# A change to a kernel

A Trainium2 kernel in raw Bass. Each change is traced through the code before it is run; then its result is given, and at the end why.

## The inputs

From the reference program:

~~~python
D_MODEL = 1024
BATCH = 1
SEQ = 256
DEPTH = 2
GRID_W = 64
CTX_LEN = 256
N_MIXERS = 3
MOD_CHUNKS = 6
NORM_EPS = 1e-6
SGU_CHUNK = 128
SGU_WIDTH = 2 * D_MODEL
SGU_GROUPS = 8
SGU_GROUP_DIM = SGU_WIDTH // SGU_GROUPS
POOL_WINDOWS = (2, 4, 8, 16)
POOL_WIDTH = D_MODEL
POOL_GROUPS = len(POOL_WINDOWS)
POOL_GROUP_DIM = POOL_WIDTH // POOL_GROUPS
HEAD_DIM = 128
N_Q_HEADS = D_MODEL // HEAD_DIM
N_KV_HEADS = 2
Q_PER_KV = N_Q_HEADS // N_KV_HEADS
AXIS_DIM = HEAD_DIM // 2
ROPE_THETA = 10000.0
ATTN_BLOCK = 128
PEER_HEADS = 8
PEER_KEYS = 128
PEER_EXPERTS = PEER_KEYS * PEER_KEYS
PEER_TOPK = 16
PEER_QDIM = 256
PEER_HALF = PEER_QDIM // 2
PEER_CHUNK = 128
kernel_name = 'hybrid_diffusion_sgu_pool_gqa_peer'
_drawn_inputs = setup_inputs
def setup_inputs(seed: int = 0) -> dict:
    key = jax.random.key(seed)
    ks = iter(jax.random.split(key, 32))
    def nrm(shape, scale):
        return jax.random.normal(next(ks), shape, jnp.float32) * scale
    d = D_MODEL
    n_sgu = len(range(0, DEPTH, N_MIXERS))
    n_pool = len(range(1, DEPTH, N_MIXERS))
    n_attn = len(range(2, DEPTH, N_MIXERS))
    qkv_w = (N_Q_HEADS + 2 * N_KV_HEADS) * HEAD_DIM
    return {
        'x': nrm((BATCH, SEQ, d), 1.0),
        'c': nrm((BATCH, d), 1.0),
        'ctx': nrm((BATCH, CTX_LEN, d), 1.0),
        'c_ctx': nrm((d,), 1.0),
        'ada_w': nrm((DEPTH, d, MOD_CHUNKS * d), 0.5 * d ** -0.5),
        'ada_b': nrm((DEPTH, MOD_CHUNKS * d), 0.02),
        'norm1_g': 1.0 + nrm((DEPTH, d), 0.05),
        'norm2_g': 1.0 + nrm((DEPTH, d), 0.05),
        'sgu_w_in': nrm((n_sgu, d, 2 * SGU_WIDTH), d ** -0.5),
        'sgu_v_gain': 1.0 + nrm((n_sgu, SGU_WIDTH), 0.05),
        'sgu_w_s': nrm((n_sgu, SGU_GROUPS, SGU_CHUNK, SGU_CHUNK), SGU_CHUNK ** -0.5),
        'sgu_b_s': 1.0 + nrm((n_sgu, SGU_GROUPS, SGU_CHUNK), 0.05),
        'sgu_w_out': nrm((n_sgu, SGU_WIDTH, d), SGU_WIDTH ** -0.5),
        'pool_w_in': nrm((n_pool, d, POOL_WIDTH), d ** -0.5),
        'pool_w_grp': nrm((n_pool, POOL_GROUPS, POOL_GROUP_DIM, POOL_GROUP_DIM), POOL_GROUP_DIM ** -0.5),
        'pool_scale': 1.0 + nrm((n_pool, POOL_WIDTH), 0.05),
        'pool_w_out': nrm((n_pool, POOL_WIDTH, d), POOL_WIDTH ** -0.5),
        'attn_w_qkv': nrm((n_attn, d, qkv_w), d ** -0.5),
        'attn_q_gain': 1.0 + nrm((n_attn, HEAD_DIM), 0.05),
        'attn_k_gain': 1.0 + nrm((n_attn, HEAD_DIM), 0.05),
        'attn_w_o': nrm((n_attn, N_Q_HEADS * HEAD_DIM, d), (N_Q_HEADS * HEAD_DIM) ** -0.5),
        'peer_w_q': nrm((DEPTH, d, PEER_HEADS * PEER_QDIM), d ** -0.5),
        'peer_k1': nrm((DEPTH, PEER_HEADS, PEER_KEYS, PEER_HALF), PEER_HALF ** -0.5),
        'peer_k2': nrm((DEPTH, PEER_HEADS, PEER_KEYS, PEER_HALF), PEER_HALF ** -0.5),
        'peer_u': nrm((DEPTH, PEER_EXPERTS, d), d ** -0.5),
        'peer_v': nrm((DEPTH, PEER_EXPERTS, d), PEER_HEADS ** -0.5),
        'final_gain': 1.0 + nrm((d,), 0.05),
    }
def setup_inputs(seed=0):
    import zlib
    import numpy as np
    out = dict(_drawn_inputs(seed))
    spreads = {}
    factors = {'norm2_g': 2.966, 'sgu_v_gain': 4.01, 'sgu_b_s': 4.168, 'pool_scale': 4.04}
    for name, (base, spread) in spreads.items():
        noise = np.random.default_rng([zlib.crc32(name.encode()), seed]).standard_normal(out[name].shape)
        drawn = base * np.exp(spread * noise) if base else spread * noise
        out[name] = __import__('jax').numpy.asarray(drawn.astype(out[name].dtype))
    for name, factor in factors.items():
        out[name] = (out[name] * factor).astype(out[name].dtype)
    return out
~~~

## The kernel

This version passes the check below. Parts that the changes do not touch are left out, as marked.

~~~python
from contextlib import ExitStack
import concourse.bass as bass
import numpy as np
from concourse import mybir
P = 128
D = 1024
KT = D // P
T = 256
TT = T // P
LAYERS = 2
CHUNKS = 6
EPS = 1e-6
SGU_W = 2048
SGU_FT = SGU_W // P
# ... lines 15 to 22 left out
RAW = 4
BANKS = 4
HALF = 512
# ... lines 26 to 32 left out
BASE = {}
# ... lines 34 to 37 left out
def build(nc, xt_d, c_d, ada_d, adab_d, n1_d, n2_d, fg_d, w_in_d, vg_d, ws_d, bs_d, w_out_d, p_in_d, p_grp_d,
# ... lines 39 to 43 left out
    stream_dram = {("w_v", 0): w_in_d[SGU_FT:2 * SGU_FT], ("w_u", 0): w_in_d[0:SGU_FT], ("w_out", 0): w_out_d,
                   ("p_in", 1): p_in_d, ("p_out", 1): p_out_d}
    for layer in range(LAYERS):
# ... lines 47 to 50 left out
    with ctx:
        def sb(name, shape, dt=fp32, at=None):
            return (at or ctx).enter_context(nc.sbuf_tensor(name, shape, dt))
        def sem(name):
            return ctx.enter_context(nc.semaphore(name))
        XT = sb("XT", [P, KT, T])
        with ExitStack() as one:
            raw = [sb(f"raw{s}", [P, KT * P], at=one) for s in range(RAW)]
        wL = [sb(f"wL{s}", [P, KT * P], f32r) for s in range(RAW)]
        wH = [sb(f"wH{s}", [P, KT * P], f32r) for s in range(RAW)]
# ... lines 61 to 64 left out
        hH, hL = hX[:, :, 0, :], hX[:, :, 1, :]
# ... lines 66 to 83 left out
        adab = sb("adab", [P, LAYERS * CHUNKS * KT])
        n1 = sb("n1", [P, LAYERS * KT])
# ... lines 86 to 90 left out
        gs = sb("gs", [P, 5, KT])
# ... lines 92 to 94 left out
        tick = sb("tick", [P, 8])
# ... lines 96 to 100 left out
        cond = sb("cond", [P, D])
        selG = sb("selG", [P, T, 2, 2], fp16)
        with ExitStack() as mix:
            UV = sb("UV", [P, 32, T], at=mix)
# ... lines 105 to 107 left out
            sq = sb("sq", [P, KT, T], at=mix)
            hf = sb("hf", [P, KT, T], at=mix)
            bs = sb("bs", [P, SGU_G, P], at=mix)
            ws = sb("ws", [P, SGU_G, P], at=mix)
            keys = sb("keys", [P, 2, HEADS, KEYS], at=mix)
            Z = sb("Z", [P, KT, PAD + T + PAD], at=mix)
        with ExitStack() as sp_:
            sb("under_spare", [P, 72 * T], at=sp_)
            spare = sb("spare", [P, KT * P], at=sp_)
        with ExitStack() as ad:
            ada_f = [sb(f"ada_f{x}", [P, D], at=ad) for x in range(16)]
        with ExitStack() as ad:
            sb("under_ada_m", [P, 112 * T], at=ad)
            ada_m = [sb(f"ada_m{x}", [P, D], at=ad) for x in range(4)]
        with ExitStack() as ad:
            sb("under_ada_u", [P, 112 * T], at=ad)
            ada_u = [sb(f"ada_u{x}", [P, D], at=ad) for x in range(2)]
        with ExitStack() as ad:
            ada_v = [sb(f"ada_v{x}", [P, D], at=ad) for x in range(4)]
        with ExitStack() as tk:
            sb("under_topk", [P, 80 * T], at=tk)
            S = sb("S", [P, TT, 2 * HEADS, KEYS], at=tk)
# ... lines 130 to 145 left out
        ring = [ctx.enter_context(nc.psum_tensor(f"ring{b}", [P, 512], fp32)) for b in range(BANKS)]
        O = [ctx.enter_context(nc.psum_tensor(f"O{b}", [P, 512], fp32)) for b in range(2)]
# ... lines 148 to 163 left out
        s_acc = sem("s_acc")
# ... lines 165 to 168 left out
        s_raw = [sem(f"s_raw{x}") for x in range(RAW)]
        s_h = sem("s_h")
        s_l0 = sem("s_l0")
        s_l1 = sem("s_l1")
        s_low = sem("s_low")
        s_low_p = sem("s_low_p")
        s_pe = sem("s_pe")
        s_bank_a = sem("s_bank_a")
        s_bank_v = sem("s_bank_v")
        s_res = sem("s_res")
        s_sq = sem("s_sq")
        s_ms = sem("s_ms")
        s_std = sem("s_std")
# ... lines 182 to 187 stand in the diff
        s_hin = sem("s_hin")
        s_vc = sem("s_vc")
        s_ssq = sem("s_ssq")
        s_vstd = sem("s_vstd")
        s_vn = sem("s_vn")
# ... lines 193 to 222 left out
        def score_bank(b, tt):
            return O[2 * (b % 2) + tt]
        def wide_before(layer, t):
            return layer * WIDE_TILES + t - NARROW
        def modcol(layer, chunk, j=0, n=KT):
            at = (layer * CHUNKS + chunk) * KT + j
            return mod[:, at:at + n]
        wsn = sq[:, :, :].rearrange("p a b -> p (a b)").rearrange("p (c n) -> p c n", c=TT)
# ... lines 231 to 233 left out
        bias_loads = [(adab[:, :], adab_d), (n1[:, :], n1_d)]
        small_loads = [(n2[:, :], n2_d), (fg[:, :], fg_d), (vg[:, :], vg_d), (ps[:, :], ps_d), (bs[:, :, :], bs_d),
                       (ws[:, :, :], ws_d)]
        BIAS, SMALL = 16 * len(bias_loads), 16 * len(small_loads)
        NORMS = 2 * LAYERS + 1
        ADA_FRONT, ADA_U0, ADA_V0, ADA_U1 = 2 * KT, 5 * KT, 6 * KT, 11 * KT
# ... lines 240 to 246 stand in the diff
        W_V, W_U, W_OUT = BASE["w_v", 0], BASE["w_u", 0], BASE["w_out", 0]
        ACT_EVACS = 32
        QUERY_NARROW, QUERY_WIDE = 3, 13
        ACT_PER_LAYER = QUERY_NARROW + EXP_TILES
        SEARCH = BAND
# ... lines 252 to 268 left out
        @block.sync
        def _(sp):
            def load(src, base, i, s, first=False):
                if not first:
# ... lines 273 to 285 stand in the diff
            sp.dma_start(csT[:, :], c_d).then_inc(s_first, 16)
# ... lines 287 to 310 stand in the diff
            sp.dma_start(keys[:, 0], k1_d[0]).then_inc(s_keys, 16)
# ... lines 312 to 318 stand in the diff
                src, base = stream_dram[name, layer], BASE[name, layer]
                done = 0
                if name == "w_q":
                    for s in range(4):
                        load(src, base, 0, s)
                    if layer == 0:
                        sp.wait_ge(s_mixed, SGU_FT)
                    else:
                        sp.wait_ge(s_pooled, PG)
                    sp.wait_ge(s_raw[0], 4 * base + 16)
                    sp.dma_start(spare[:, :], src[4]).then_inc(s_raw[0], 16)
                    for s in range(1, 4):
                        load(src, base, 1, s)
                    done = 8
                if name == "u":
                    with sp.Fori(0, BAND // 4) as i:
                        for s in range(4):
                            load(src, base, i, s)
                    for k in range(KT):
                        for s in range(4):
                            load(src, base, BAND // 4 + k, s)
                        if k == 0:
                            sp.wait_ge(s_sel, layer + 1)
                        load_ada(ada_u, ADA_U[layer] + k)
                    done = BAND + 4 * KT
                if (name, layer) == ("v", 0):
                    with sp.Fori(0, V_LO // 4) as i:
                        for s in range(4):
                            load(src, base, i, s)
# ... lines 348 to 353 left out
                with sp.Fori(done // 4, tiles // 4) as i:
                    for s in range(4):
                        load(src, base, i, s)
            for p in range(4):
                sp.wait_ge(s_hf, p + 1)
                sp.dma_start(out_d[:, 2 * p:2 * p + 2, :], hf[:, 2 * p:2 * p + 2, :]).then_inc(s_out, 16)
            sp.wait_ge(s_out, 64)
        @block.gpsimd
        def _(pool):
            pool.memset(ident[:, :], 0.0).then_inc(s_const, 1)
            pool.memset(mean_w[:, :], 1.0 / D).then_inc(s_const, 1)
# ... lines 365 to 367 left out
            pool.wait_ge(s_const, 4)
            pool.affine_select(out=ident[:, :], in_=ident[:, :], compare_op=ALU.not_equal, fill=1.0, base=0,
                               pattern=[[-1, P]], channel_multiplier=1).then_inc(s_const, 1)
            def low_second(base, i, s, n=1, place=None):
# ... lines 372 to 377 stand in the diff
            def front_low(t):
                pool.wait_ge(s_h, t + 1)
                for at in (0, HALF):
                    nc.gpsimd.tensor_tensor(wL[t % RAW][:, at:at + HALF], raw[t % RAW][:, at:at + HALF],
                                            wH[t % RAW][:, at:at + HALF].bitcast(fp32), ALU.subtract).then_inc(s_first_l, 1)
            def low_whole(base, i, s):
                pool.wait_ge(s_h, 4 * i + (base + s + 1))
                nc.gpsimd.tensor_tensor(wL[s % RAW][:, :], raw[s % RAW][:, :], wH[s % RAW][:, :].bitcast(fp32),
                                        ALU.subtract).then_inc(s_low_p, 1)
            for layer in range(LAYERS):
                base, end = (0, BASE["p_in", 1])[layer], BASE["u", layer]
# ... lines 389 to 397 stand in the diff
                else:
                    for s in range(4):
                        low_second(base, 0, s)
                    pool.wait_ge(s_l1, BASE["w_q", 1] - HALVES[1])
                for t in range(16):
                    low_second(BASE["w_q", layer], 0, t, place=spare if t == 4 else None)
# ... lines 404 to 406 left out
                if layer == 0:
                    pool.wait_ge(s_h, BASE["p_in", 1] + 3)
                    pool.wait_ge(s_acc, ADA_U1)
                    pool.dma_start(UV[:, 0:8, :], p_grp_d).then_inc(s_late, 16)
                    pool.wait_ge(s_pe, BASE["v", 0] + 116)
                    pool.dma_start(keys[:, 0], k1_d[1]).then_inc(s_late, 16)
                    pool.dma_start(keys[:, 1], k2_d[1]).then_inc(s_late, 16)
        @block.scalar
        def _(act):
            def split_high(base, i, s, place=None):
                act.wait_ge(s_raw[s % RAW], 16 * i + (base + s) // 4 * 16 + 16)
                nc.scalar.activation(wH[s % RAW][:, :], (place or raw[s % RAW])[:, :], ACT.Copy).then_inc(s_h, 1)
            def ahead(base, i, s):
                split_high(base, i, s + 3)
            def square(j):
                return nc.scalar.activation(sq[:, j, :], XT[:, j, :], ACT.Square).then_inc(s_sq, 1)
            def root(n):
                for tt in range(TT):
                    act.wait_ge(s_ms, TT * n + tt + 1)
                    nc.scalar.activation(std[:, tt:tt + 1], O[tt][:, 0:1], ACT.Sqrt, bias=eps[:, :]).then_inc(s_std, 1)
            def high_h(n, k):
                act.wait_ge(s_xn, KT * n + k + 1)
                nc.scalar.activation(hH[:, k, :], sq[:, k, :], ACT.Identity,
                                     bias=modcol(n // 2, 3 * (n % 2), k, 1)).then_inc(s_hH, 1)
            def norm(n):
                root(n)
                if n % 2:
                    split_high(BASE["w_q", n // 2], 0, 2)
# ... lines 435 to 437 left out
            def gated_high(f, count):
                act.wait_ge(s_gf, count)
                nc.scalar.activation(gH[:, f, :], UV[:, SGU_FT + f, :], ACT.Copy).then_inc(s_gH, 1)
            def warm():
                nc.scalar.activation(tick[:, 6:7], eps[:, :], ACT.Gelu)
            def warm_root():
                nc.scalar.activation(tick[:, 6:7], eps[:, :], ACT.Sqrt)
            for dst, src in bias_loads:
                act.dma_start(dst, src).then_inc(s_bias, 16)
# ... lines 447 to 450 left out
            for x in range(2):
                act.wait_ge(s_row, x + 1)
                nc.scalar.activation(cond[:, x * HALF:x * HALF + HALF], O[2 + x][:, :], ACT.Copy).then_inc(s_cond, 1)
            act.wait_ge(s_x, 16)
            for j in range(KT):
                square(j)
# ... lines 457 to 471 stand in the diff
                if layer == 0:
                    def tokens_out(g):
                        act.wait_ge(s_pe, (10, 11, 12, 16)[g])
                        for c in range(TT):
                            nc.scalar.activation(vtok[:, c, g * HALF:g * HALF + HALF], gate_bank(g, c)[:, :], ACT.Gelu)\
                                .then_inc(s_bank_a, 2)
                    def tokens_squared(g):
                        for c in range(TT):
                            act.wait_ge(s_bank_a, 4 + 4 * g + 2 * c + 2)
# ... lines 481 to 504 stand in the diff
                            gated_high(f, f + 1)
                    gated_high(14, 15)
                    ahead(W_OUT, 0, 0)
                    gated_high(15, 16)
                    act.wait_ge(s_small, SMALL)
                    act.wait_ge(s_sv, SGU_FT)
                    for x in range(2):
                        nc.scalar.activation(O[2 + x][:, :], cond[:, x * HALF:x * HALF + HALF], ACT.Copy).then_inc(s_filled, 1)
                    for j in range(KT):
                        for kk in range(2):
                            if 0 < 2 * j + kk < 15:
                                ahead(W_OUT, j // 2, 2 * (j % 2) + kk)
# ... lines 517 to 523 left out
                else:
# ... lines 525 to 530 left out
                    def tile_out(j):
                        act.wait_ge(s_pe, base + j + 1)
# ... lines 533 to 574 left out
                for t in range(16):
                    if t == 1:
                        act.wait_ge(s_pe, BASE["w_q", layer] + 1)
# ... lines 578 to 580 left out
                    act.wait_ge(s_pe, BASE["w_q", layer] + t + 1)
                    if t < QUERY_NARROW:
                        nc.scalar.activation(UV[:, t, :], ring[t % 4][:, 0:T], ACT.Copy).then_inc(s_bank_a, 1)
                    else:
                        nc.scalar.activation(UV[:, t, :], ring[t % 4][:, T:2 * T], ACT.Copy).then_inc(s_query, 1)
# ... lines 586 to 595 left out
                def search_experts(lo, hi, first=False):
                    with act.Fori(lo // 4, hi // 4) as i:
                        for s in range(4):
# ... lines 599 to 604 left out
                            act.wait_ge(s_pe, 4 * i + (BASE["u", layer] + s + 1))
# ... lines 606 to 611 left out
                for t in range(40, 44):
# ... lines 613 to 616 left out
                    act.wait_ge(s_pe, BASE["u", layer] + t + 1)
                    nc.scalar.activation(R[:, t, :], ring[t % 4][:, T:2 * T], ACT.Copy).then_inc(s_hl, 1)
# ... lines 619 to 627 left out
                def wide_experts(lo, hi):
                    with act.Fori(lo // 4, hi // 4) as i:
                        for s in range(4):
# ... lines 631 to 633 left out
                            act.wait_ge(s_pe, 4 * i + (BASE["u", layer] + BAND + s + 1))
# ... lines 635 to 640 left out
                act.wait_ge(s_acc, ADA_U[layer] + KT)
                wide_experts(104 - BAND, BAND - 4)
                def split_gated(i, s, first=False):
                    if not first:
                        act.wait_ge(s_pe, 4 * i + (BASE["v", layer] + s - 3))
                    nc.scalar.activation(gateH[s % 4][:, :], R[:, ds(4 * i + s, 1), :].rearrange("p a t -> p (a t)"),
                                         ACT.Copy).then_inc(s_gH2, 1)
                last = BAND // 4 - 1
                for s in range(4):
# ... lines 650 to 656 left out
                    act.wait_ge(s_pe, BASE["u", layer] + BAND + 4 * last + s + 1)
                    nc.scalar.activation(R[:, BAND + 4 * last + s, :], ring[s][:, T:2 * T], ACT.Copy).then_inc(s_hl, 1)
# ... lines 659 to 661 left out
                def ahead_gated(i, s):
                    split_gated(i, s + 3)
                    split_high(base, i, s + 3)
                split_gated(0, 2, first=True)
# ... lines 666 to 670 left out
                for s in (1, 2, 3):
                    split_high(base, last, s + 3)
                    if s == 1:
                        act.wait_ge(s_gated, NGRP * (2 * layer + 2))
                    split_gated(last, s + 3)
                with act.Fori(last + 1, 31) as i:
                    for s in range(4):
                        ahead_gated(i, s)
# ... lines 679 to 691 stand in the diff
                norm(2 * layer + 2)
        @block.vector
        def _(dve):
            steps = [0]
            def step(ins):
                steps[0] += 1
                ins.then_inc(s_vstep, 1)
                return steps[0]
            def after(n):
                dve.wait_ge(s_vstep, n)
            def low_first(base, i, s, n=1, place=None):
                width = D if base < W_OUT and base + 4 * i + s < W_OUT else HALF
# ... lines 704 to 712 stand in the diff
                                        ALU.subtract).then_inc(s_l0, 4)
            def low_tile(base, i, s):
                dve.wait_ge(s_h, 4 * i + (base + s + 1))
                nc.vector.tensor_tensor(wL[s % RAW][:, :], raw[s % RAW][:, :], wH[s % RAW][:, :].bitcast(fp32),
                                        ALU.subtract).then_inc(s_low, 1)
            def ahead(base, i, s):
                low_first(base, i, s + 2)
            def ahead_whole(base, i, s):
                low_tile(base, i, s + 2)
            def add_ada(tile, at):
                nc.vector.scalar_tensor_tensor(tile[:, :], tile[:, :], 1.0, cond[:, :], ALU.mult, ALU.mult,
                                               accum_out=mod[:, at:at + 1]).then_inc(s_acc, 1)
            def add_ada_psum(tile, at):
                both = O23[:, :]
                nc.vector.scalar_tensor_tensor(tile[:, :], tile[:, :], 1.0, both, ALU.mult, ALU.mult,
                                               accum_out=mod[:, at:at + 1]).then_inc(s_acc, 1)
# ... lines 729 to 731 left out
            def ada_tile(place, m, psum=False):
                dve.wait_ge(s_ada[m % 4], 16 * ((m - ADA_FRONT) // 4 + 1))
                (add_ada_psum if psum else add_ada)(place[m % len(place)], m)
            def modulations(lo_chunk, hi_chunk, norms, unit=None):
                lo, hi = lo_chunk * KT, hi_chunk * KT
                dve.wait_ge(s_acc, hi)
                last = step(nc.vector.tensor_tensor(mod[:, lo:hi], mod[:, lo:hi], adab[:, lo:hi], ALU.add))
# ... lines 739 to 741 left out
                for m in norms:
                    gain = (n1, n2)[m % 2]
                    last = step(nc.vector.scalar_tensor_tensor(gs[:, m, :], modcol(m // 2, 3 * (m % 2) + 1), 1.0,
# ... lines 745 to 749 left out
            def scaled(n, k):
                nc.vector.scalar_tensor_tensor(sq[:, k, :], XT[:, k, :], gs[:, n, k:k + 1], O[2][:, 0:T], ALU.mult,
                                               ALU.mult).then_inc(s_xn, 1)
            def low_h(n, k):
                dve.wait_ge(s_hH, KT * n + k + 1)
                nc.vector.scalar_tensor_tensor(hL[:, k, :], sq[:, k, :], modcol(n // 2, 3 * (n % 2), k, 1),
                                               hH[:, k, :].bitcast(fp32), ALU.add, ALU.subtract).then_inc(s_hin, 1)
            def norm(n):
                inverse_root(n)
                dve.wait_ge(s_rstd, n + 1)
                if n == NORMS - 1:
                    for k in range(KT):
                        ins = nc.vector.scalar_tensor_tensor(hf[:, k, :], XT[:, k, :], fg[:, k:k + 1], O[2][:, 0:T], ALU.mult,
                                                             ALU.mult)
                        if k % 2:
                            ins.then_inc(s_hf, 1)
# ... lines 766 to 781 left out
            def window_ready(g):
                def ends(row):
                    return row.rearrange("p (b e) -> p b e", e=PAD)[:, 0:T // PAD:T // PAD - 1, :]
                place, hi_t, lo_t = window(0), ends(window(1)), ends(window(2))
                if g == PG - 1:
                    step(nc.vector.tensor_scalar(place[:, 0:P], iota_b[:, :], 0.0, None, ALU.add))
                    after(step(nc.vector.tensor_scalar(place[:, P:T], iota_b[:, :], float(P), None, ALU.add)))
                half = float(1 << g)
                after(steps[0])
                step(nc.vector.memset(window(3 + g), 0.5 / half))
                step(nc.vector.tensor_scalar(hi_t, ends(place), half, float(T), ALU.add, ALU.min))
                after(step(nc.vector.tensor_scalar(lo_t, ends(place), -half, 0.0, ALU.add, ALU.max)))
                after(step(nc.vector.tensor_tensor(hi_t, hi_t, lo_t, ALU.subtract)))
                step(nc.vector.reciprocal(ends(window(3 + g)), hi_t))
# ... lines 796 to 831 stand in the diff
                        nc.vector.scalar_tensor_tensor(
                            hf[:, f % 8, :].rearrange("p (c t) -> p c t", c=TT),
                            O[f % 4][:, 0:T].rearrange("p (c t) -> p c t", c=TT), vg[:, f:f + 1],
                            bs[:, g:g + 1, :].to_broadcast([P, TT, P]), ALU.mult, ALU.add).then_inc(s_sv, 1)
                    def gate_by(f):
                        dve.wait_ge(s_sv, f + 1)
                        dve.wait_ge(s_bank_a, 4 + SGU_FT + f + 1)
                        nc.vector.tensor_tensor(UV[:, SGU_FT + f, :], hf[:, f % 8, :], UV[:, f, :], ALU.mult)\
                            .then_inc(s_gf, 1)
                    def gated_low(f):
                        dve.wait_ge(s_gH, f + 1)
                        nc.vector.tensor_tensor(gL[:, f, :], UV[:, SGU_FT + f, :], gH[:, f, :].bitcast(fp32),
                                                ALU.subtract).then_inc(s_gL, 1)
                    for t in range(16):
                        if t < 14:
                            ahead(W_U, t // 4, t % 4)
# ... lines 848 to 850 left out
                        if t == 0:
                            dve.wait_ge(s_vc, 8)
                            nc.vector.tensor_reduce(ssum[:, :], ssq[:, :].rearrange("p (c f) -> p c f", c=TT), AX.X,
                                                    ALU.add).then_inc(s_ssq, 1)
                        if t == 1:
# ... lines 856 to 858 left out
                            for c in range(TT):
                                nc.vector.tensor_scalar(wsn[:, c, :], ws[:, :, :].rearrange("p g t -> p (g t)"),
                                                        ssum[:, c:c + 1], None, ALU.mult).then_inc(s_vn, 1)
# ... lines 862 to 878 left out
                    for j in range(KT):
# ... lines 880 to 887 left out
                        dve.wait_ge(s_pe, W_OUT + 4 * (j // 2) + 3 + j % 2)
                        residual(0, 2, j, ring[j % 4]).then_inc(s_bank_v, 1)
                else:
# ... lines 891 to 896 left out
                    def pooled_low(n):
                        dve.wait_ge(s_gH, SGU_FT + n + 1)
                        f = POOL_ORDER[n]
                        nc.vector.scalar_tensor_tensor(gL[:, n, :], pool_bank(n)[:, 0:T], ps[:, f:f + 1],
                                                       gH[:, n, :].bitcast(fp32), ALU.mult, ALU.subtract).then_inc(s_gL, 1)
# ... lines 902 to 1207 left out
        def _(pe):
            mm = nc.tensor.matmul
            def tile_product(base, i, s, bank, xH, xL, k0=0, first=True, last=True, pairs=None, whole=None, by_pool=None):
# ... lines 1211 to 1214 left out
                for k in range(KT):
# ... lines 1216 to 1224 left out
                    ins = mm(bank[:, 0:T], b, xH[:, k0 + k, :], start=False, stop=(last and k == KT - 1))
                ins.then_inc(s_pe, 1)
            def first_tiles(base, n, emptied, before, count):
# ... lines 1228 to 1230 left out
                def low(t, k):
                    ins = mm(ring[t][:, 0:T], wH[t][:, k * P:k * P + P], hL[:, k, :], start=False, stop=(k == KT - 1))
# ... lines 1233 to 1257 left out
            def gate_block(g, s, kk):
                k = 2 * s + kk
                if g == 0:
                    pe.wait_ge(s_hH, k + 1)
                n = BLOCK_GROUPS * s + g if g < BLOCK_GROUPS else BLOCK_TILES + s
                if g < BLOCK_GROUPS:
                    pe.wait_ge(s_first_l, 2 * n + kk + 1)
                elif kk == 0:
                    pe.wait_ge(s_l0, 4 * s + 4)
                high = wH[n % RAW][:, kk * HALF:kk * HALF + HALF]
                low = wL[n % RAW][:, kk * HALF:kk * HALF + HALF]
                for tt in range(TT):
                    a = hH[:, k, tt * P:tt * P + P]
                    mm(gate_bank(g, tt)[:, :], a, high, start=(k == 0), stop=False)
                    mm(gate_bank(g, tt)[:, :], a, low, start=False, stop=False)
                if g == 0:
                    pe.wait_ge(s_hin, k + 1)
                for tt in range(TT):
                    ins = mm(gate_bank(g, tt)[:, :], hL[:, k, tt * P:tt * P + P], high, start=False, stop=(k == KT - 1))
                if kk:
                    ins.then_inc(s_pe, 1)
# ... lines 1279 to 1285 left out
            def mean(n, j):
                pe.wait_ge(s_sq, KT * n + j + 1)
                for tt in range(TT):
                    ins = mm(O[tt][:, 0:P], sq[:, j, tt * P:tt * P + P], mean_w[:, :], start=(j == 0), stop=(j == KT - 1))
                    if j == KT - 1:
                        ins.then_inc(s_ms, 1)
            def spread(n, bank=None):
                pe.wait_ge(s_inv, n + 1)
                for tt in range(TT):
                    ins = mm((O[2] if bank is None else bank)[:, tt * P:tt * P + P], inv[:, tt:tt + 1].to_broadcast([P, P]), ident[:, :],
                             start=True, stop=True)
                ins.then_inc(s_rstd, 1)
# ... lines 1298 to 1300 left out
            def mix_tile(f):
# ... lines 1302 to 1305 left out
                for c in range(TT):
                    ins = mm(O[f % 4][:, c * P:c * P + P], vtok[:, c, f * P:f * P + P],
                             wsn[:, c, f // (SGU_FT // SGU_G) * P:f // (SGU_FT // SGU_G) * P + P], start=True, stop=True)
                ins.then_inc(s_mixed, 1)
            def group_product(n):
# ... lines 1311 to 1317 left out
                for kk in range(2):
                    at, k = (2 * f + kk) * P, f // 2 * 2 + kk
                    ins = mm(pool_bank(n)[:, 0:T], wg[:, at:at + P], vtok[:, 0, k * T:k * T + T],
                             start=(kk == 0), stop=(kk == 1))
                ins.then_inc(s_pg, 1)
            def scores(layer, j):
# ... lines 1324 to 1330 left out
                for tt in range(TT):
                    ins = mm(score_bank(b, tt)[:, j % 4 * P:j % 4 * P + P], UV[:, j, tt * P:tt * P + P],
                             keys[:, j % 2, j // 2, :], start=True, stop=True)
                    if j % 4 == 3:
                        ins.then_inc(s_sc, 1)
            pe.wait_ge(s_const, 5)
            pe.wait_ge(s_silu, 1)
            for k in range(KT):
                ins = mm(O[2 + k // 4][:, k % 4 * P:k % 4 * P + P], csT[:, k:k + 1].to_broadcast([P, P]), ident[:, :],
                         start=True, stop=True)
                if k % 4 == 3:
                    ins.then_inc(s_row, 1)
            keep_clock(6)
# ... lines 1344 to 1360 stand in the diff
                    pe.wait_ge(s_cond, 2)
                    for s in range(4):
                        gate_block(3, s, 0)
                        gate_block(3, s, 1)
                    for t in range(16):
                        pe.wait_ge(s_bank_a, (6, 8, 10, 12)[t] if t < 4 else 16 + t + 1)
                        tile_product(W_U, t // 4, t % 4, ring[t % 4], hH, hL)
# ... lines 1368 to 1382 left out
                else:
# ... lines 1384 to 1386 left out
                    def out_blocks(j, lo, hi):
                        for k in range(lo, hi):
                            if k % 4 == 0:
                                pe.wait_ge((s_l0, s_l1)[k // 4], BASE["p_out", 1] - HALVES[1] + j + 1)
# ... lines 1391 to 1395 left out
                            ins = mm(ring[j % 4][:, 0:T], b, gH[:, k, :], start=False, stop=(k == KT - 1))
                        if hi == KT:
                            ins.then_inc(s_pe, 1)
# ... lines 1399 to 1427 left out
                if layer == 0:
                    pe.wait_ge(s_acc, ADA_U0)
# ... lines 1430 to 1440 left out
                def query_product(i, s):
                    base, bank = BASE["w_q", layer], ring[s]
                    for k in range(KT):
# ... lines 1444 to 1447 left out
                        ins = mm(bank[:, 0:T], wL[s][:, k * P:k * P + P], hH[:, k, :], start=False, stop=(k == KT - 1))
# ... lines 1449 to 1458 left out
                def grids(i, x, band):
                    pe.wait_ge(s_one, 2 * i + ((2 * layer + band) * NGRP + x + 1))
                    for t in range(GRP):
                        grid = (O, ring)[band][x][:, t * BAND:(t + 1) * BAND]
                        for part in range(2):
                            ins = mm(grid, oneB[x][:, t, :], oneA[x][:, t, part, :], start=(part == 0), stop=(part == 1))
                    ins.then_inc(s_grid, 1)
                def wide_product(base, i, s, bank, lows, made):
                    pe.wait_ge(lows, 4 * i + (base - made + s + 1))
                    for k in range(KT):
                        mm(bank[:, :], wH[s][:, k * P:k * P + P], hX[:, k, :, :].rearrange("p two t -> p (two t)"),
                           start=(k == 0), stop=False)
                        ins = mm(bank[:, 0:T], wL[s][:, k * P:k * P + P], hH[:, k, :], start=False, stop=(k == KT - 1))
# ... lines 1472 to 1483 left out
                for a in range(3):
                    for tt in range(TT):
                        ins = nc.tensor.transpose(O[a][:, tt * P:tt * P + P], sel[:, a, tt, :], ident[:, :])
# ... lines 1487 to 1505 left out
                def values(i, s, first=False, last=False):
                    pe.wait_ge(s_gL2, 4 * i + (layer * EXP_TILES + s + 1))
                    pe.wait_ge(s_low, 4 * i + (base - WHOLE[layer] + s + 1))
                    for half in range(2):
                        high = wH[s][:, half * HALF:half * HALF + HALF]
                        low = wL[s][:, half * HALF:half * HALF + HALF]
                        for tt in range(TT):
# ... lines 1513 to 1517 left out
                            ins = mm(o[:, :], b, high, start=False, stop=last)
# ... lines 1519 to 1540 left out
                for j in range(KT):
# ... lines 1542 to 1546 left out
                    for tt in range(TT):
                        ins = nc.tensor.transpose(ring[j // 2][:, (j % 2) * T + tt * P:(j % 2) * T + tt * P + P],
# ... lines 1549 to 1604 left out
~~~

## The check

Each version is built for the chip and then run in the instruction-level simulator with its race detector on. The run must end, and the outputs must be finite and agree with the reference within bounds. A version can fail by a data race, a semaphore race, a deadlock, NaN or inf, wrong values, a read of memory that it has not written, or a refusal by the build. The simulator fills memory that was never written with NaN and refuses most reads of bytes that still belong to an earlier tile. The race detector takes semaphore waits and drains, with what follows from them, as order. Queue order serves between TensorE's matmuls and transposes, except in the row-tile case below; on another engine it does not order a compute instruction's write after an earlier compute instruction's read, whatever the distance. It also counts as data races, when nothing orders them, two engines on one PSUM bank and 32-partition quadrant, reads included; two matmuls from different row tiles of one tiling mode into one bank and quadrant; and two Pool instructions in which different Q7 cores both read or both write the same 16 partitions, the cores being counted from each operand's start partition. A wait on an engine's compute instruction covers its earlier compute instructions. Most reads of SBUF or PSUM bytes last written under another tensor's name are refused, padding included.

## Change 1, to the kernel above

~~~diff
--- before.py
+++ after.py
@@ -182,6 +182,9 @@
         s_inv = sem("s_inv")
         s_rstd = sem("s_rstd")
         s_first_l = sem("s_first_l")
+        s_unit = sem("s_unit")
+        s_gain = sem("s_gain")
+        s_rooted = sem("s_rooted")
         s_xn = sem("s_xn")
         s_hf = sem("s_hf")
         s_hH = sem("s_hH")
@@ -240,7 +243,7 @@
         ADA_U = (ADA_U0, ADA_U1)
         ADA_END = 12 * KT
         ADA_SLOTS = tuple(s for s in range(12) if s % 3 < 2)
-        OUT_ADA = (1, 1, 1, 1, 2, 1, 2, 1, 1, 1, 1, 1, 1, 1, 0, 0)
+        OUT_ADA = (1,) * 12 + (0,) * 4
         BLOCK_GROUPS = 3
         BLOCK_TILES = 4 * BLOCK_GROUPS
         V_LO, V_HI = BAND, 124
@@ -273,13 +276,16 @@
                     sp.wait_ge(s_pe, 4 * i + (base + s - 3))
                 tile = src[s] if first else src[ds(4 * i + s, 1)]
                 sp.dma_start(raw[s % RAW][:, :], tile).then_inc(s_raw[s % RAW], 16)
-            def load_ada(place, m):
-                sp.wait_ge(s_acc, m - len(place) + 1)
+            def load_ada(place, m, first=False):
+                if not first:
+                    sp.wait_ge(s_acc, m - len(place) + 1)
                 sp.dma_start(place[m % len(place)][:, :], ada_d[m]).then_inc(s_ada[m % 4], 16)
             def load_front(n):
                 sp.dma_start(ada_f[n][:, :], ada_d[n // 2 + (KT, 0)[n % 2]]).then_inc(s_front[n], 16)
             def load_gate(t):
-                load(stream_dram["w_v", 0], 0, t // 4, t % 4, first=(t < 4))
+                if t >= RAW:
+                    sp.wait_ge(s_first_l, 2 * (t - RAW) + 2)
+                sp.dma_start(raw[t % RAW][:, :], stream_dram["w_v", 0][t]).then_inc(s_raw[t % RAW], 16)
             def load_ada_v(x, k):
                 sp.wait_ge(s_acc, KT * x + (ADA_V0 + k - 3))
                 sp.dma_start(ada_v[k % 4][:, :], ada_d[ds(KT * x + (ADA_V0 + k), 1)]).then_inc(s_ada[k % 4], 16)
@@ -287,24 +293,26 @@
             sp.dma_start(XT[:, :, :], xt_d).then_inc(s_x, 16)
             for g in range(4):
                 if g == 0:
-                    load(stream_dram["w_v", 0], 0, 0, 0, first=True)
+                    load_gate(0)
                 load_front(4 * g)
                 load_front(4 * g + 1)
-                if g == 0:
-                    load(stream_dram["w_v", 0], 0, 0, 1, first=True)
-                else:
-                    load_gate(3 * g)
-                    load_gate(3 * g + 1)
+                load_gate(3 * g + (g == 0))
                 load_front(4 * g + 2)
                 load_front(4 * g + 3)
+                if g:
+                    load_gate(3 * g + 1)
                 load_gate(3 * g + 2)
+            m = ADA_FRONT
             for t in range(BLOCK_TILES, 16):
                 load_gate(t)
+                load_ada(ada_m, m, first=True)
+                m += 1
+            load(stream_dram["w_u", 0], W_U, 0, 0)
             for dst, src in small_loads:
                 sp.dma_start(dst, src).then_inc(s_small, 16)
-            m = ADA_FRONT
             for t in range(16):
-                load(stream_dram["w_u", 0], W_U, t // 4, t % 4)
+                if t:
+                    load(stream_dram["w_u", 0], W_U, t // 4, t % 4)
                 if t < 8 or t > 11:
                     load_ada(ada_m, m)
                     m += 1
@@ -312,7 +320,7 @@
             sp.dma_start(keys[:, 1], k2_d[0]).then_inc(s_keys, 16)
             for t in range(16):
                 load(stream_dram["w_out", 0], W_OUT, t // 4, t % 4)
-                if 2 < t < 15:
+                if 4 < t < 13:
                     load_ada(ada_m, m)
                     m += 1
             for name, layer, tiles in STREAM[3:]:
@@ -372,6 +380,12 @@
                 pool.wait_ge(s_h, 4 * i + (base + s + 1))
                 nc.gpsimd.tensor_tensor(wL[s % RAW][:, HALF:], (place or raw[s % RAW])[:, HALF:],
                                         wH[s % RAW][:, HALF:].bitcast(fp32), ALU.subtract).then_inc(s_l1, n)
+            def low_early(s, n=1):
+                pool.wait_ge(s_h, W_OUT + s + 1)
+                for at in range(0, D, 2 * P):
+                    ins = nc.gpsimd.tensor_tensor(wL[s][:, at:at + 2 * P], raw[s][:, at:at + 2 * P],
+                                                  wH[s][:, at:at + 2 * P].bitcast(fp32), ALU.subtract)
+                ins.then_inc(s_l1, n)
             def low_out(i, s, n=1):
                 pool.wait_ge(s_h, 4 * i + (W_OUT + s + 1))
                 nc.gpsimd.tensor_tensor(wL[s][:, :], raw[s][:, :], wH[s][:, :].bitcast(fp32), ALU.subtract).then_inc(s_l1, n)
@@ -389,9 +403,10 @@
                 if layer == 0:
                     for t in range(BLOCK_TILES):
                         front_low(t)
-                    low_out(0, 0, W_OUT + 1)
-                    for s in range(1, 4):
-                        low_out(0, s)
+                    low_early(0, W_OUT + 1)
+                    low_early(1)
+                    low_early(2)
+                    low_out(0, 3)
                     with pool.Fori(1, 4) as i:
                         for s in range(4):
                             low_out(i, s)
@@ -457,15 +472,26 @@
             root(0)
             split_high(W_V, 0, 0)
             def front_h(k):
-                act.wait_ge(s_xn, k + 1)
-                nc.scalar.activation(hH[:, k, :], sq[:, k, :], ACT.Copy).then_inc(s_hH, 1)
+                act.wait_ge(s_acc, 2 * k + 1)
+                nc.scalar.activation(gs[:, 0, k:k + 1], modcol(0, 1, k, 1), ACT.Identity, scale=n1[:, k:k + 1],
+                                     bias=adab[:, KT + k:KT + k + 1]).then_inc(s_gain, 1)
+                act.wait_ge(s_acc, 2 * k + 2)
+                nc.scalar.activation(modcol(0, 0, k, 1), modcol(0, 0, k, 1), ACT.Identity,
+                                     bias=adab[:, k:k + 1]).then_inc(s_gain, 1)
+                act.wait_ge(s_gain, 2 * k + 2)
+                high_h(0, k)
+            def front_high(t):
+                if t >= RAW:
+                    act.wait_ge(s_pe, t - RAW + 1)
+                split_high(W_V, 0, t)
+            act.wait_ge(s_unit, 1)
             for g in range(4):
                 front_h(2 * g)
                 if g:
-                    split_high(W_V, 0, 3 * g)
-                split_high(W_V, 0, 3 * g + 1)
+                    front_high(3 * g)
+                front_high(3 * g + 1)
                 front_h(2 * g + 1)
-                split_high(W_V, 0, 3 * g + 2)
+                front_high(3 * g + 2)
                 if g == 2:
                     warm()
             for layer in range(LAYERS):
@@ -481,24 +507,24 @@
                             nc.scalar.activation((sq, hf)[c][:, 2 * g:2 * g + 2, :].rearrange("p a b -> p (a b)"),
                                                  vtok[:, c, g * HALF:g * HALF + HALF], ACT.Square,
                                                  accum_out=ssq[:, 4 * c + g:4 * c + g + 1]).then_inc(s_vc, 1)
-                    split_high(W_V, 3, 0)
+                    front_high(12)
+                    front_high(13)
                     tokens_out(0)
-                    split_high(W_V, 3, 1)
+                    front_high(14)
                     tokens_out(1)
-                    split_high(W_V, 3, 2)
+                    front_high(15)
                     tokens_out(2)
-                    split_high(W_V, 3, 3)
                     for g in range(3):
                         tokens_squared(g)
                         split_high(W_U, 0, g)
                     tokens_out(3)
                     for t in range(16):
+                        ahead(W_U, t // 4, t % 4)
                         if t == 0:
                             tokens_squared(3)
                             act.wait_ge(s_ssq, 1)
                             nc.scalar.activation(vstd[:, :], ssum[:, :], ACT.Sqrt, bias=eps[:, :], scale=1.0 / SGU_W)\
                                 .then_inc(s_vstd, 1)
-                        ahead(W_U, t // 4, t % 4)
                         act.wait_ge(s_pe, W_U + t + 1)
                         nc.scalar.activation(UV[:, t, :], ring[t % 4][:, 0:T], ACT.Gelu).then_inc(s_bank_a, 1)
                         for f in HIGH_AT.get(t, ()):
@@ -679,13 +705,15 @@
                 warm_root()
                 ahead_gated(31, 0)
                 if layer < LAYERS - 1:
-                    for s in (1, 2, 3):
+                    for s in (1, 2):
                         ahead(base, 31, s)
                 act.wait_ge(s_half, layer + 1)
                 for tt in range(TT):
                     nc.scalar.activation(otok[:, tt, 0:512], O[2 * tt][:, :], ACT.Copy).then_inc(s_oc_a, 1)
                 act.wait_ge(s_pe, base + EXP_TILES)
                 nc.scalar.activation(otok[:, 1, 512:1024], O[3][:, :], ACT.Copy).then_inc(s_oc_a, 1)
+                if layer < LAYERS - 1:
+                    ahead(base, 31, 3)
                 for j in range(KT):
                     act.wait_ge(s_res, KT * layer + j + 1)
                     square(j)
@@ -704,9 +732,6 @@
                 dve.wait_ge(s_h, 4 * i + (base + s + 1))
                 nc.vector.tensor_tensor(wL[s % RAW][:, 0:width], (place or raw[s % RAW])[:, 0:width],
                                         wH[s % RAW][:, 0:width].bitcast(fp32), ALU.subtract).then_inc(s_l0, n)
-            def front_rest(k):
-                dve.wait_ge(s_hH, k + 1)
-                nc.vector.tensor_tensor(hL[:, k, :], sq[:, k, :], hH[:, k, :].bitcast(fp32), ALU.subtract).then_inc(s_hin, 1)
             def front_low(t):
                 dve.wait_ge(s_h, t + 1)
                 nc.vector.tensor_tensor(wL[t % RAW][:, :], raw[t % RAW][:, :], wH[t % RAW][:, :].bitcast(fp32),
@@ -796,36 +821,41 @@
             nc.vector.memset(tick[:, 1:2], 0.0).then_inc(s_bank_v, 4)
             nc.vector.memset(tick[:, 2:3], 0.0).then_inc(s_bank_a, 4)
             dve.wait_ge(s_bias, BIAS)
-            after(step(nc.vector.tensor_scalar(adab[:, KT:2 * KT], adab[:, KT:2 * KT], 1.0, None, ALU.add)))
+            nc.vector.scalar_tensor_tensor(adab[:, KT:2 * KT], adab[:, KT:2 * KT], 1.0, n1[:, 0:KT], ALU.add, ALU.mult)\
+                .then_inc(s_unit, 1)
             dve.wait_ge(s_cond, 2)
+            def rooted(k):
+                return step(nc.vector.tensor_tensor(sq[:, k, :], XT[:, k, :], O[1][:, 0:T], ALU.mult))
             for k in range(KT):
                 ada_front(2 * k)
                 if k == 0:
                     inverse_root(0)
+                elif k == 2:
+                    for j in range(2, KT):
+                        last = rooted(j)
+                    nc.vector.memset(tick[:, 0:1], 0.0).then_inc(s_rooted, 1)
+                    low_h(0, 1)
                 else:
-                    front_rest(k - 1)
-                dve.wait_ge(s_acc, 2 * k + 1)
-                step(nc.vector.scalar_tensor_tensor(gs[:, 0, k:k + 1], modcol(0, 1, k, 1), adab[:, KT + k:KT + k + 1],
-                                                    n1[:, k:k + 1], ALU.add, ALU.mult))
+                    low_h(0, k - 1)
                 ada_front(2 * k + 1)
                 if k == 0:
                     dve.wait_ge(s_x, 16)
                     dve.wait_ge(s_rstd, 1)
-                    for j in range(KT):
-                        last = step(nc.vector.tensor_tensor(sq[:, j, :], XT[:, j, :], ring[3][:, 0:T], ALU.mult))
-                    after(last)
-                dve.wait_ge(s_acc, 2 * k + 2)
-                after(step(nc.vector.tensor_tensor(modcol(0, 0, k, 1), modcol(0, 0, k, 1), adab[:, k:k + 1], ALU.add)))
-                nc.vector.tensor_scalar(sq[:, k, :], sq[:, k, :], gs[:, 0, k:k + 1], modcol(0, 0, k, 1), ALU.mult, ALU.add)\
-                    .then_inc(s_xn, 1)
-            front_rest(KT - 1)
+                if k < 2:
+                    last = rooted(k)
+                after(last)
+                dve.wait_ge(s_gain, 2 * k + 1)
+                nc.vector.tensor_scalar(sq[:, k, :], sq[:, k, :], gs[:, 0, k:k + 1], None, ALU.mult).then_inc(s_xn, 1)
+            low_h(0, KT - 1)
+            m = ADA_FRONT
             for t in range(BLOCK_TILES, 16):
                 front_low(t)
+                ada_tile(ada_m, m)
+                m += 1
             low_first(W_U, 0, 0)
             low_first(W_U, 0, 1)
             for layer in range(LAYERS):
                 if layer == 0:
-                    m = ADA_FRONT
                     def gate_tile(f):
                         dve.wait_ge(s_mixed, f + 1)
                         g = f // (SGU_FT // SGU_G)
@@ -1344,17 +1374,20 @@
             for j in range(KT):
                 mean(0, j)
             keep_clock(6)
-            spread(0, ring[3])
+            spread(0, O[1])
             keep_clock(8, ring[2])
             for layer in range(LAYERS):
                 if layer == 0:
                     for s in range(4):
                         gate_block(0, s, 0)
                         if s == 0:
-                            pe.wait_ge(s_xn, 1)
-                        gate_block(1, s, 0)
+                            gate_block(1, s, 0)
                         gate_block(0, s, 1)
+                        if s:
+                            gate_block(1, s, 0)
                         gate_block(1, s, 1)
+                        if s == 0:
+                            pe.wait_ge(s_rooted, 1)
                         gate_block(2, s, 0)
                         gate_block(2, s, 1)
                     pe.wait_ge(s_acc, ADA_FRONT)
~~~

### Trace

1. Hunks in order.
 - New semaphores `s_unit`, `s_gain`, `s_rooted`.
 - `OUT_ADA` now sums to 12 instead of 16.
 - `load_ada` may skip its wait. `load_gate` waits on `s_first_l`.
 - The sync order is new: `ada_m` tiles 16..19 load with the last gate tiles, `w_u` tile 0 loads early, and the `w_out` window is `4 < t < 13`.
 - Pool gains `low_early`, which writes `wL[s]` in four pieces.
 - ScalarE computes `gs[:,0,k]` and the chunk-0 shift. `front_high` waits on `s_pe`. The w_u `ahead` moves up, and the last v `ahead` (s=3) moves down.
 - VectorE folds `n1` into `adab`, splits the rooting, uses `low_h`, and takes four ada tiles after `front_low`.
 - PE spreads into `O[1]` and waits on `s_rooted` instead of `s_xn`.

2. Values. VectorE makes `adab[:, KT:2*KT]` = (adab+1)·n1. ScalarE then makes mod·n1 + that, with `scale=n1[...]` and `bias=adab[...]`. This equals (mod+adab+1)·n1, the old gain. `sq` = XT·rstd·gain, and `high_h(0,k)` adds the shift as bias; `low_h` adds the same shift and subtracts hH. The algebra holds. The Trainium skill's ScalarE page allows per-partition pointer scale and bias in an ACTIVATE, so the operands are legal.

3. Is each cross-engine value ordered? ScalarE waits `s_unit` 1, which follows `dve.wait_ge(s_bias, BIAS)`, so `n1` and `adab` are loaded. For k=0 it waits `s_acc` 1 (n even is the scale tile, chunk 1), writes the gain, then waits `s_acc` 2 and writes the shift in place. It waits `s_gain` 2 before `high_h`. VectorE waits `s_gain` 1 before reading `gs`. At k=7 the values are `s_acc` 15 and 16, `s_gain` 16 and 15. `low_h` reads the shift after `s_hH` k+1, later on ScalarE than the shift. Only ScalarE increments `s_gain`.

4. Is `sq` safe? `rooted` at k=0 follows `s_rstd` 1, issued by PE after every `mean`, so PE has finished reading the squares. At k=2 the loop roots 2..7 and `last` names the final one; `after(last)` covers every later k. At k=0 and k=1 `last` is that k's own step. Read-after-write and in-place overwrite are both held.

5. Does `O[1]` collide? ScalarE's `root(0)` reads it before `s_std`, VectorE raises `s_inv` afterwards, and the spread waits `s_inv`. The definition of `gate_bank` is left out; the waits (6,8,10,12) on ring[0..3], with two increments per token bank, put groups 0 and 1 on ring banks. Group 3 waits `s_acc` ADA_FRONT and `s_cond` 2, which free O[2] and O[3], so group 2 is left with O[0] and O[1]. The `pe.wait_ge(s_rooted, 1)` sits before the first `gate_block(2,...)`, and the `tick` memset that raises it follows all eight rootings. Group 1 no longer needs `s_xn`, since ring[3] is not the spread bank.

6. Does `s_rooted` make a cycle? PE first runs (0,0,0), (1,0,0), (0,0,1), (1,0,1), needing hH 1 and 2 and hin 1 and 2. VectorE gives hin 1 at k=1, then at k=2 roots, signals and gives hin 2. ScalarE's `front_h(1)` precedes any PE wait. `front_high(4)` wants `s_pe` 1, tile 0, which needs hin 2; VectorE's route there has only `ada_front(4)` and `s_hH` 2. No cycle.

7. Middle and last trips. `front_high(7)` waits `s_pe` 4: tile 3 is (0,1), needing hin 4, given at VectorE k=4 after `front_h(3)`. `front_high(10)` waits `s_pe` 7: tile 6 needs hin 6, given at k=6. `front_high(15)` waits 12, tile 11, the last of group 2; `tokens_out(1)` before it waits only 11. The `s_pe` order stays tile order 0,1,2 in each s.

8. Slot reuse without the old load wait. `load_gate(4)` waits `s_first_l` 2: Pool finished tile 0, which itself followed `s_h` 1, so both readers of raw[0] are done. `load_gate(15)` waits 24, the total of Pool's 12 tiles. `wH[t%4]` is written after `s_pe` t−3, and PE had waited on Pool's low for that tile. `wL[t%4]` is written after `s_h` t+1, behind the same wait. `w_u` tile 0 waits `s_pe` 13, meaning tile 12 and its `s_l0` are over. These close.

9. Sync queue: can a gate load hold back a front tile that is needed? `load_gate(6)` wants `s_first_l` 6, hence `front_high(2)` after `front_h(1)`, fronts 0..3. `load_gate(9)` wants tile 5, after `front_h(3)`, fronts 6 and 7, issued in trip g=1. `load_gate(11)` wants tile 7, after `front_h(4)`. All precede.

10. Ada counts. Loads: 4+12+8=24, tiles 16..39, and `ADA_U0` is 40. Uses: 4 after `front_low`, 8 in the w_u loop, 12 in `OUT_ADA`. The using lines are left out; the sums agree. The unwaited loads m=16..19 take slots 0..3 for the first time, and `ada_m` starts 112·T words above its base. The tensor list is partly left out; nothing printed shows a live tensor there at these loads. In w_u, t=4 loads m=24 after `s_acc` 21, the first slot's tile, as m=20 formerly waited for `s_acc` 17. In w_out, t=5 loads 32 after tile 28 (use 0), and t=12 loads 39 after tile 35 (use 7) with `s_pe` 41. Use 11 falls at j=5; PE reaches 41 needing, of the residuals, only 0 and 1. No ring of waits.

11. Pool pieces: four disjoint 256-column subtractions, one increment of n on the last. A wait on it covers the earlier three. `low_early(0, W_OUT + 1)` keeps the `s_l1` total, and every operand starts at partition 0.

12. ScalarE moves. `ahead(W_U,0,0)` now waits for w_u tile 3, whose load needs `s_pe` 16, already met by `tokens_out(3)`, and ada m=22 needs `s_acc` 19, taken before VectorE's w_u loop. The moved `ahead(base,31,3)` splits p_in tile 2 after waits on `s_half` and `s_pe` base+128; no p_in product is needed for those. Pool's `BASE["p_in", 1] + 3` is merely reached later.

13. Forecast: no failure is found. The riskiest new access is PE's group 2 writing `O[1]` after VectorE's reads, closed by `pe.wait_ge(s_rooted, 1)` behind the memset that follows the rootings. Residual doubt lies in left-out lines such as the ada uses.

Verdict before the run: it passes the check (chance of passing: 84 in 100).

### Result

The version failed with a data race.

~~~text
RaceCondition: Single-core race (core 0)
WRITE(raw0) without proper synchronization with prior op READ(wL0) which is PE instruction #50, but this WRITE is only synchronized with PE instructions through #30. The current op is SDMA packets on HWDGE queue of SP (qSPDynamicHW) engines 0,1,2,3,4,5,6,7,8,9,10,11,12,13,14,15 (#14 on engine 0).
Prior Instruction I-7784 :  PE Matmult out=[dt.float32@ring1_set:[[512, 128], [1, 512]]] in=[dt.float32r@wL0_set:[[1024, 128], [1, 512]], dt.float32r@hX_set+128:[[4096, 128], [1, 128]]] start_tensor_calc=False stop_tensor_calc=False tile_size=(128, 128) tile_position=(0, 0) 
Current Instruction I-67 :  SP DMACopy wait:S[s_first_l]>=2 out=[dt.float32@raw0_set:[[1024, 128], [1, 1024]]] in=[dt.float32@in_w_in_set+2621440:[[1024, 128], [1, 1024]]] queue=qSPDynamicHW mode=Copy oob_is_err=True cce_op=AluOpType.bypass single_packet=False ant_dge_precooked=True  update:S[s_raw0]+=16
~~~

## Trying a fix

The blocked write is SP's load I-67 with wait `s_first_l` 2: `load_gate(4)`, since offset 2621440 is 20 tiles of 131072, that is `SGU_FT` + 4. The earlier read, PE #50, is a `gate_block(0, 0, 0)` product using `wL[0]`; the load is ordered only after PE #30. The `raw` tensors leave their `ExitStack` before `wL` is allocated, so `raw[s]` and `wL[s]` share bytes. Pool's two halves of tile 0 raise `s_first_l` to 2 before PE has read them. The change replaced `load`'s wait on `s_pe` by that count; step 8 checked only the readers of `raw`. Every `load_gate` with t from 4 to 15 has the slip. The load must follow PE's last product of tile t-4, `s_pe` t-3. The other printed loads, those through `load`, keep that wait.

~~~diff
--- before.py
+++ after.py
@@ -285,5 +285,5 @@
             def load_gate(t):
                 if t >= RAW:
-                    sp.wait_ge(s_first_l, 2 * (t - RAW) + 2)
+                    sp.wait_ge(s_pe, t - RAW + 1)
                 sp.dma_start(raw[t % RAW][:, :], stream_dram["w_v", 0][t]).then_inc(s_raw[t % RAW], 16)
             def load_ada_v(x, k):
~~~

`s_pe` t-3 follows both halves of tile t-4, whose products waited for Pool, so all users of the shared bytes are done. The new risk is a cycle with front tiles queued behind gate loads: `load_gate(4)` needs hin 2, hence front 4; `load_gate(7)` needs hin 4, hence front 8; `load_gate(10)` needs hin 6, hence front 12. All are issued earlier. Left-out lines and the changed ada schedule could still hide another fault. Chance of passing: 82 in 100.

The patched version passed the check.

The pass confirms that waiting for `s_pe` `t - RAW + 1` closes the race and that no cycle arises with the front tiles; the patched version was not run on a chip. The patch cures the fault. It gives up one part of the change, gate loads issued while PE still multiplies tile t-4. One way to keep that would be load buffers on bytes apart from `wL`.

## Why change 1 failed

The deciding rule is that a write must be ordered after every reader of the same bytes, whatever name the reader uses. It comes from the check and the message; the aliasing comes from the code. Before the change, the `s_pe` wait in `load` covered the matmuls, and through PE's own waits the reads by Pool and ScalarE as well.

On a chip the DMA could equally replace `wL0` before or during the matmul, since no semaphore orders the two.

The trace in hindsight. Step 8 went wrong: "Pool finished tile 0, which itself followed `s_h` 1, so both readers of raw[0] are done." It took `raw` and `wL` for separate memory and counted only readers under the name `raw`.

The diff hinted at the fault: the wait on `s_pe` that it removed from the gate loads reached past the reads by ScalarE and Pool to the matmuls. Step 8 checked `s_pe` for ScalarE's write of `wH`, for the low write behind it and for `w_u` tile 0, but not for the gate loads. Its remark on `wL[t%4]` looked only at the low write, not at the DMA that lands there earlier, so its "These close" is false for those loads.

Step 13 inherits this, naming `O[1]` as the riskiest access. That access held in the patched version, which passed with those lines unchanged.

To carry over. When a change replaces the wait in front of a buffer's reload, look up where that buffer is allocated and list the readers of every tensor on the same bytes; an `ExitStack` that closes before the next allocation means the two can share memory.
